# A change to a kernel

A Trainium2 kernel in raw Bass. Each change is traced through the code before it is run; then its result is given, and at the end why.

## The inputs

From the reference program:

~~~python
D_MODEL = 1024
BATCH = 1
SEQ = 256
DEPTH = 2
GRID_W = 64
CTX_LEN = 256
HEAD_DIM = 64
A_Q_HEADS = 8
A_KV_HEADS = 2
B_Q_HEADS = 8
B_KV_HEADS = 2
C_HEADS = 16
Q_BLOCK = 128
WINDOW = 128
NA_ROWS = 8
NA_COLS = 16
ROPE_THETA = 10000.0
D_FF = 2816
N_EXPERTS = 8
TOP_K = 2
D_FF_EXPERT = 3584
N_MOD = 6
EPS = 1e-6
NEG_INF = -1e30
ATTN_SCALE = HEAD_DIM ** -0.5
kernel_name = 'hybrid_dit_prefix_block'
_drawn_inputs = setup_inputs
def setup_inputs(seed: int = 0) -> dict:
    key = jax.random.key(seed)
    keys = iter(jax.random.split(key, 64))
    ne, no = (DEPTH + 1) // 2, DEPTH // 2
    in_even = (A_Q_HEADS + 2 * A_KV_HEADS + B_Q_HEADS + 2 * B_KV_HEADS) * HEAD_DIM
    mix_even = (A_Q_HEADS + B_Q_HEADS) * HEAD_DIM
    mix_odd = C_HEADS * HEAD_DIM
    def normal(shape, scale):
        return scale * jax.random.normal(next(keys), shape, jnp.float32)
    def gain(shape):
        return 1.0 + normal(shape, 0.05)
    return {
        'x': normal((BATCH, SEQ, D_MODEL), 1.0),
        'c': normal((BATCH, D_MODEL), 1.0),
        'ctx': normal((BATCH, CTX_LEN, D_MODEL), 1.0),
        'c_ctx': normal((D_MODEL,), 1.0),
        'e_w_mod': normal((ne, D_MODEL, N_MOD * D_MODEL), D_MODEL ** -0.5),
        'e_b_mod': normal((ne, N_MOD * D_MODEL), 0.02),
        'e_g_pre_mix': gain((ne, D_MODEL)),
        'e_g_post_mix': gain((ne, D_MODEL)),
        'e_g_pre_ffn': gain((ne, D_MODEL)),
        'e_g_post_ffn': gain((ne, D_MODEL)),
        'e_w_in': normal((ne, D_MODEL, in_even), D_MODEL ** -0.5),
        'e_w_out': normal((ne, mix_even, D_MODEL), mix_even ** -0.5),
        'e_g_q': gain((ne, HEAD_DIM)),
        'e_g_k': gain((ne, HEAD_DIM)),
        'e_sink': normal((ne, B_Q_HEADS), 0.5),
        'e_w_gate': normal((ne, D_MODEL, D_FF), D_MODEL ** -0.5),
        'e_w_up': normal((ne, D_MODEL, D_FF), D_MODEL ** -0.5),
        'e_w_down': normal((ne, D_FF, D_MODEL), D_FF ** -0.5),
        'o_w_mod': normal((no, D_MODEL, N_MOD * D_MODEL), D_MODEL ** -0.5),
        'o_b_mod': normal((no, N_MOD * D_MODEL), 0.02),
        'o_g_pre_mix': gain((no, D_MODEL)),
        'o_g_post_mix': gain((no, D_MODEL)),
        'o_g_pre_ffn': gain((no, D_MODEL)),
        'o_g_post_ffn': gain((no, D_MODEL)),
        'o_w_in': normal((no, D_MODEL, 3 * mix_odd), D_MODEL ** -0.5),
        'o_w_out': normal((no, mix_odd, D_MODEL), mix_odd ** -0.5),
        'o_rpb': normal((no, C_HEADS, 2 * NA_ROWS - 1, 2 * NA_COLS - 1), 0.1),
        'o_w_router': normal((no, D_MODEL, N_EXPERTS), D_MODEL ** -0.5),
        'o_w_gate': normal((no, N_EXPERTS, D_MODEL, D_FF_EXPERT), D_MODEL ** -0.5),
        'o_w_up': normal((no, N_EXPERTS, D_MODEL, D_FF_EXPERT), D_MODEL ** -0.5),
        'o_w_down': normal((no, N_EXPERTS, D_FF_EXPERT, D_MODEL), D_FF_EXPERT ** -0.5),
    }
def setup_inputs(seed=0):
    import zlib
    import numpy as np
    out = dict(_drawn_inputs(seed))
    spreads = {}
    factors = {'e_g_q': 8.0, 'e_g_k': 4.078, 'e_sink': 8.0, 'o_g_post_ffn': 2.94, 'o_rpb': 3.788}
    for name, (base, spread) in spreads.items():
        noise = np.random.default_rng([zlib.crc32(name.encode()), seed]).standard_normal(out[name].shape)
        drawn = base * np.exp(spread * noise) if base else spread * noise
        out[name] = __import__('jax').numpy.asarray(drawn.astype(out[name].dtype))
    for name, factor in factors.items():
        out[name] = (out[name] * factor).astype(out[name].dtype)
    return out
~~~

## The kernel

This version passes the check below. Parts that the changes do not touch are left out, as marked.

~~~python
from contextlib import ExitStack
import concourse.bass as bass
from concourse import mybir
import numpy as np
P = 128
D = 1024
KD = D // P
SEQ = 256
CTX = 256
TILES = (SEQ + CTX) // P
LAT_TILES = SEQ // P
GRID_W = 64
ROWS = SEQ // GRID_W
# ... lines 14 to 17 left out
EXPERTS = 8
QKV_E = 1536
GROUP_E = QKV_E // 2
QK_E = 10 * DH
HEADS_O = 16
# ... lines 23 to 26 left out
ROW_SHIFTS = 2 * ROWS - 1
# ... lines 28 to 35 left out
N = 512
SLOT = 4 * N
RAW = 6
SPLIT = 3
FFC = 256
# ... lines 41 to 43 left out
ITEM_COLS = 12
EVEN_BANKS = [(0, 1, 4, 5), (2, 3, 6, 7)]
ODD_BANKS = [(0, 1, 2, 7), (0, 1, 2, 7), (3, 4, 5, 6), (0, 1, 2, 7), (3, 4, 5, 6), (0, 1, 2, 7)]
# ... lines 47 to 63 left out
C_COL = C_ROPE + 4 * 32
C_IOTA = C_COL + GRID_W
C_TRI = C_IOTA + P
C_E8 = C_TRI + P
C_SEL = C_E8 + EXPERTS
C_ALL = C_SEL + 2
def shape_constants():
# ... lines 71 to 78 left out
    for t in range(2):
        token = t * P + i
        row, col = (token // GRID_W).astype(np.float32), (token % GRID_W).astype(np.float32)
# ... lines 82 to 95 left out
class Chain:
    def __init__(self, eng, sem):
        self.eng, self.sem, self.n = eng, sem, 0
    def add(self, ins):
        ins.then_inc(self.sem, 1)
        self.n = self.n + 1
    def wait(self):
        self.eng.wait_ge(self.sem, self.n)
def build(nc, a):
    with ExitStack() as ctx:
        def sem(name):
            return ctx.enter_context(nc.semaphore(name))
        def sems(prefix, names):
            return {n: sem(f"{prefix}_{n}") for n in names.split()}
        def sb(name, shape, dt=F32, scope=ctx):
            return scope.enter_context(nc.sbuf_tensor(name, shape, dt))
# ... lines 112 to 114 left out
        rpb_sb = sb("rpb_sb", [HEADS_O * ROW_SHIFTS, P])
        x_lat = sb("x_lat", [P, LAT_TILES, D])
        hh = sb("hh", [P, KD, N], F32R)
        hl = sb("hl", [P, KD, N], F32R)
        o_sb = sb("o_sb", [P, D])
        const = sb("const", [P, C_ALL])
        vt = sb("vt", [P, 2, 80])
        silu_c = sb("silu_c", [P, KD, 2])
        mod = sb("mod", [P, 2, N_MOD * KD, 2])
        coef_a = sb("coef_a", [P, 2, 2, KD, 2])
        coef_g = sb("coef_g", [P, 2, 2, KD, 2])
        qk_gain = sb("qk_gain", [P, 2, DH])
        sink = sb("sink", [P, 8])
# ... lines 128 to 134 stand in the diff
        neg_max = sb("neg_max", [P, 2, 8])
        sink_arg = sb("sink_arg", [P, 2, 8])
        sink_exp = sb("sink_exp", [P, 2, 8])
        exp_sum = sb("exp_sum", [P, 2, 8])
        exp_inv = sb("exp_inv", [P, 2, 8])
        with ExitStack() as even:
            x_ctx = sb("x_ctx", [P, 2, D], F32, even)
# ... lines 142 to 144 left out
            with ExitStack() as s:
                qkv = sb("qkv", [P, TILES, QKV_E], F32, s)
# ... lines 147 to 156 left out
        with ExitStack() as s:
# ... lines 158 to 160 left out
            o_bias = sb("o_bias", [P, 4, SEQ], F32, s)
            o_p = sb("o_p", [P, 2, 2, N], F32, s)
            o_pt = sb("o_pt", [P, 2, 2, N], F32, s)
        with ExitStack() as s:
            m_gate = sb("m_gate", [P, 1, D], F32, s)
            m_tmp = sb("m_tmp", [P, 2, D], F32, s)
            m_mod = sb("m_mod", [P, 2, KD, P], F32, s)
            m_acc = sb("m_acc", [P, 2, D], F32, s)
            h_hi = sb("h_hi", [P, 2, D], F32R, s)
            h_lo = sb("h_lo", [P, 2, D], F32R, s)
            m_silu = sb("m_silu", [P, 1, FFC], F32, s)
# ... lines 172 to 175 left out
            pick = sb("pick", [P, 2, P], F32R, s)
# ... lines 177 to 184 left out
            items = sb("items", [P, 7, ITEM_COLS], F32, s)
# ... lines 186 to 188 left out
            table = sb("table", [1, 16], I32, s)
        ps = ctx.enter_context(nc.psum_tensor("ps", [P, 8, N], F32))
        bias_dram = nc.dram_tensor("bias_scratch", [HEADS_O * ROW_SHIFTS, GRID_W, P], F32, kind="Internal").ap()
# ... lines 192 to 200 left out
        mods = sems("mod", "bc_hi bc_lo row turned taken")
        act_chain, dve_chain = sem("act_chain"), sem("dve_chain")
        st = sems("set", "vt silu_c vec coef0 coef1 pool")
        norms = [sems(f"norm{i}", "root xn xt t1 hi lo") for i in range(5)]
        router = sems("router", "logits back exp ex sel rank")
        gates = [sems(f"gate{i}", "bc sb") for i in range(5)]
        resids = [sems(f"resid{i}", "root x") for i in range(5)]
        gemms = [sems(f"gemm{i}", "act dve") for i in range(2)]
        ffns = [sems(f"ffn{i}", "silu h t hi lo") for i in range(3)]
        attns = [sems(f"attn{i}", "s nm p t pta ptd o osb ot oth otl") for i in range(2)]
        qk = sems("qk", "ssq root ready t act dve")
        bias = sems("bias", "rows wrote pool")
        bias_landed = [sem(f"bias_landed{i}") for i in range(4)]
        route_ready, pick_ready, gathered, ht_hi, ht_lo = (sem(n) for n in
# ... lines 215 to 217 left out
        acc_added = [sem(f"acc_added{t}") for t in range(2)]
        out_stored = sem("out_stored")
        def used(s, turns=0):
            return slot_used, turns * RAW + s + 1
        even_plan = {"groups": 2 * TILES, "even": True}
        odd_plan = {"groups": 4, "even": False}
        qkv_p = [[qkv[:, b, i * GROUP_E:i * GROUP_E + N] for i in range(2)] for b in range(2)]
        qkv_pt = [[qkv[:, 2 + b, i * GROUP_E:i * GROUP_E + N] for i in range(2)] for b in range(2)]
        def qkv_parts(n, t):
            src = ps[:, EVEN_BANKS[n % 2][t], :]
# ... lines 228 to 231 left out
            if n == 1:
                return [(qkv[:, t, N:GROUP_E], src[:, 0:256]),
                        (queries[1][:, 0], src[:, 256:512].rearrange("p (c d) -> p c d", d=DH))]
            return [(queries[1][:, 1], src[:, 0:256].rearrange("p (c d) -> p c d", d=DH)),
                    (qkv[:, t, GROUP_E + 8 * DH:QKV_E], src[:, 256:512])]
        def nkeys(plan, g):
            return N if not plan["even"] or g // 2 < LAT_TILES else CTX
        def has_sink(plan, g):
            return plan["even"] and g % 2 == 1
# ... lines 241 to 244 left out
        def qk_root():
            return qk_t[:, 9, 64:104]
        def attention_mod(at):
            return MIX_MODS + QK_MODS + at // 2
# ... lines 249 to 255 stand in the diff
                    mod_copy(attention_mod(at) - 1, 7)
                if at < pairs:
                    g, n = at // 4, nkeys(plan, at // 4)
                    act.wait_ge(s["nm"], at + 1)
                    if at >= 2:
                        act.wait_ge(s["t"], at - 1)
                    for i in range(2):
                        h = 2 * (at % 4) + i
                        ins = act.activation(buf(p, at % 2, i)[:, 0:n], ps[:, 2 * (at % 2) + i, 0:n], ACT.Exp,
                                             bias=neg_max[:, g % 2, h:h + 1], accum_out=exp_sum[:, g % 2, h:h + 1])
                    if has_sink(plan, g):
# ... lines 267 to 272 stand in the diff
                    act.activation(buf(pt, (at - 1) % 2, 0)[:, 0:n], ps[:, 4, 0:n], ACT.Copy).then_inc(s["pta"], 1)
                for half in range(2):
                    t = turned_out(at, half, pairs)
                    if t is not None:
                        act.wait_ge(s["ot"], 2 * t + half + 1)
                        act.activation(hh[:, 4 * half:4 * half + 4, t * P:(t + 1) * P],
                                       ps[:, 7, :].rearrange("p (k n) -> p k n", n=P), ACT.Copy).then_inc(s["oth"], 1)
                if plan["even"] and at < pairs:
                    split_to(mod_slot(MIX_MODS + QK_MODS) + at + 2)
        block = ctx.enter_context(nc.Block())
        @block.sync
        def _(sp):
            sp.dma_start(const[:], a["constants"]).then_inc(const_loaded, 16)
            for layer, rows in (("e", vrow0), ("o", vrow1)):
                sp.dma_start(rows[0:48, :], a[f"{layer}_b_mod"].rearrange("o (r p) -> (o r) p", p=P)).then_inc(vec_loaded, 16)
                for i, g in enumerate(("pre_mix", "post_mix", "pre_ffn", "post_ffn")):
                    sp.dma_start(rows[48 + 8 * i:56 + 8 * i, :],
                                 a[f"{layer}_g_{g}"].rearrange("o (r p) -> (o r) p", p=P)).then_inc(vec_loaded, 16)
            sp.dma_start(vrow0[80:88, :], a["c"].rearrange("o (r p) -> (o r) p", p=P)).then_inc(vec_loaded, 16)
            sp.dma_start(vrow0[88:96, :], a["c_ctx"].rearrange("(r p) -> r p", p=P)).then_inc(vec_loaded, 16)
            sp.dma_start(x_lat[:], a["x"].rearrange("o (t p) d -> p (o t) d", p=P)).then_inc(x_loaded, 16)
            sp.dma_start(x_ctx[:], a["ctx"].rearrange("o (t p) d -> p (o t) d", p=P)).then_inc(x_loaded, 16)
            def fill(s, pairs, turns=0):
                before = s - RAW
                if before >= 0:
                    sp.wait_ge(lo_ready, turns * RAW + before + 1)
                for dst, src in pairs:
                    sp.dma_start(dst, src).then_inc(raw_landed[s % RAW], 16)
            def fill_projection(s, w, n, half):
                dst = raw[:, s % RAW, :].rearrange("p (k n) -> p k n", n=N)
                src = w.rearrange("o (k p) n -> p (o k) n", p=P)[:, 4 * half:4 * half + 4, n * N:(n + 1) * N]
# ... lines 304 to 313 left out
            def swiglu_stream(first, chunks, wg, wu, wd, expert_k, expert_b, item_turns):
                def gu(s, kk, turns, j):
                    for half in range(2):
                        dst = raw[:, (s + half) % RAW, :].rearrange("p (k n) -> p k n", n=N)
# ... lines 318 to 320 left out
                def down(s, kk, turns, j):
                    dst = raw[:, s % RAW, :].rearrange("p (b n) -> p b n", n=D)
# ... lines 323 to 348 left out
            with sp.Fori(0, EXPERTS - 1) as i:
                swiglu_stream(MOE_S, CHUNKS_O, og, ou, od, i * KD, i * (D_FFE // P), i * turns_per_item)
            sp.wait_ge(route_ready, 1)
            n_items = sp.value_load(table[0:1, ITEM_COLS:ITEM_COLS + 1], min_val=EXPERTS, max_val=EXPERTS + 3)
            with sp.Fori(EXPERTS - 1, n_items) as i:
                e = sp.value_load(table[0:1, bass.ds(i, 1)], min_val=0, max_val=EXPERTS - 1)
                swiglu_stream(MOE_S, CHUNKS_O, og, ou, od, e * KD, e * (D_FFE // P), i * turns_per_item)
# ... lines 356 to 364 stand in the diff
            pool.memset(eps[:], EPS).then_inc(st["pool"], 1)
            pool.memset(rpb_sb[:], 0.0).then_inc(st["pool"], 1)
            for i, name in enumerate(("e_g_q", "e_g_k")):
                pool.dma_start(qk_gain[:, i, :], bass.AP(a[name].tensor, 0, [[0, P], [1, DH]])).then_inc(misc_loaded, 16)
            pool.dma_start(sink[:], bass.AP(a["e_sink"].tensor, 0, [[0, P], [1, 8]])).then_inc(misc_loaded, 16)
            pool.dma_start(w_router[:], a["o_w_router"].rearrange("o (k p) e -> p (o k) e", p=P)).then_inc(misc_loaded, 16)
            pool.wait_ge(st["pool"], 3)
            for h in range(HEADS_O):
                r0 = NA_ROWS - ROWS
                pool.dma_start(rpb_sb[h * ROW_SHIFTS:(h + 1) * ROW_SHIFTS, GRID_W - NA_COLS:GRID_W - NA_COLS + RPB_W],
                               a["o_rpb"][0, h, r0:r0 + ROW_SHIFTS, :]).then_inc(bias["rows"], 16)
            pool.wait_ge(bias["rows"], 16 * HEADS_O)
            n_rows = HEADS_O * ROW_SHIFTS
            pool.dma_start(bass.AP(bias_dram.tensor, 0, [[GRID_W * P, n_rows], [P, GRID_W], [1, P]]),
                           bass.AP(rpb_sb, 0, [[P, n_rows], [0, GRID_W], [1, P]])).then_inc(bias["wrote"], 16)
            pool.wait_ge(bias["wrote"], 16)
            def mask_unit(u):
                pool.wait_ge(bias_landed[u % 4], 32 * (u // 4 + 1))
                v = o_bias[:, u % 4, :].rearrange("p (k c) -> p k c", c=GRID_W)
# ... lines 384 to 403 stand in the diff
            ahead = [0]
            def hi(s, turns=0):
                act.wait_ge(raw_landed[s % RAW], turns * 32 + 32 * (s // RAW + 1))
                if s >= SPLIT:
                    act.wait_ge(*used(s - SPLIT, turns))
                act.activation(whi[:, s % SPLIT, :], raw[:, s % RAW, :], ACT.Copy).then_inc(hi_ready, 1)
            def split_to(s):
# ... lines 411 to 416 left out
            def mod_copy(c, bank):
# ... lines 418 to 420 left out
                act.activation(mod_row[:, c % 2, :], ps[:, bank, :], ACT.Copy).then_inc(mods["row"], 1)
            def rms(src, col, signal):
                chain.wait()
                chain.add(act.activation(o_sb[:], src, ACT.Square, accum_out=ssq[:, col:col + 1]))
# ... lines 425 to 430 stand in the diff
                        act.wait_ge(x_ready[0], x_ready[1] + i - i0 + 1)
                    rms(x_tile(t), 4 + i, m["root"])
            def norm_hi(m, tiles, mod_tile, i0=0, dst=None):
                for i, t in enumerate(tiles, i0):
                    if dst is None:
                        act.wait_ge(m["t1"], i + 1)
                        act.activation(hh[:, :, t * P:(t + 1) * P], mod_tile[:, i % 2], ACT.Copy).then_inc(m["hi"], 1)
                    else:
                        act.wait_ge(router["back"], i + 1)
                        act.activation(dst[:, i, :], ps[:, 2 + 2 * i:4 + 2 * i, :].rearrange("p b n -> p (b n)"),
                                       ACT.Copy).then_inc(m["hi"], 1)
            def gate(g, dst, rows=(0,), banks=(6, 4)):
                for n, (j, bank) in enumerate(zip(rows, banks)):
                    act.wait_ge(g["bc"], n + 1)
                    act.activation(dst[:, j, :], bank_pair(bank), ACT.Copy).then_inc(g["sb"], 1)
# ... lines 446 to 449 left out
            def swiglu(f, first, m_tiles, silu, hth):
                def silu_chunk(kk, turns):
                    act.wait_ge(*used(first + (3 * kk if kk else 1), turns))
                    act.activation(silu[:], ps[:, 0:m_tiles, 0:FFC], ACT.Silu).then_inc(f["silu"], 1)
# ... lines 454 to 484 left out
            act.activation(silu_c[:], ps[:, 0, 80:96].rearrange("p (j k) -> p k j", j=2), ACT.Silu).then_inc(st["silu_c"], 1)
# ... lines 486 to 490 left out
            for c in range(MIX_MODS):
                split_to(mod_slot(c) + 3)
                mod_copy(c, c % 2)
                split_to(mod_slot(c) + 4)
            norm_hi(norms[0], range(TILES), f_mod)
            for n in range(3):
                split_to(WIN0_S + 2 * n + 3)
                for t in range(2):
                    act.wait_ge(*used(WIN0_S + 2 * n + 1))
                    for dst, src in qkv_parts(n, t):
                        ins = act.activation(dst, src, ACT.Copy)
                    ins.then_inc(gemms[0]["act"], 1)
                split_to(WIN0_S + 2 * n + 4)
            spread_conditioning()
            split_to(mod_slot(MIX_MODS) + 3)
            act.wait_ge(qk["ssq"], 1)
            act.activation(qk_root(), qk_ssq(), ACT.Sqrt, scale=1.0 / DH, bias=eps[:, 0:1]).then_inc(qk["root"], 1)
            for c in range(MIX_MODS, MIX_MODS + QK_MODS):
# ... lines 509 to 521 stand in the diff
            def gates_and_roots():
                gate(gates[1], f_gate, (0,), (6,))
                gate(gates[2], f_gate, (1,), (4,))
                norm_roots(norms[2], (2, 3), x_ready=(resids[0]["x"], 2))
            swiglu_all(ffns[0], FFA_S, 2, CHUNKS_E, f_silu, f_hth, 0, gates_and_roots,
                       lambda: norm_hi(norms[2], (2, 3), f_mod))
            resid_roots(resids[1], 2, lambda i: used(FFB_S - 1), lambda i: bank_pair(3 + 2 * i))
            swiglu_all(ffns[1], FFB_S, 2, CHUNKS_E, f_silu, f_hth, 0,
                       lambda: norm_roots(norms[3], (0, 1), x_ready=(resids[1]["x"], 0)),
                       lambda: norm_hi(norms[3], (0, 1), f_mod))
            ahead[0] = WIN1_S + 2
# ... lines 533 to 538 stand in the diff
                    act.wait_ge(*used(WIN1_S + 2 * n + 1))
                    src = ps[:, ODD_BANKS[n][b], :]
                    if n < 2:
                        ins = act.activation(o_q[:, 4 * n + b, :], src[:, 0:SEQ], ACT.Copy, scale=SCALE)
                    elif n < 4:
                        ins = act.activation(o_k[:, 4 * (n - 2) + b, :], src, ACT.Copy)
                    else:
                        ins = act.activation(o_v[:, b, (n - 4) * N:(n - 3) * N], src, ACT.Copy)
# ... lines 547 to 571 stand in the diff
                def put_turn():
                    act.wait_ge(put_turned, i + 1)
                    act.activation(put_t[:].rearrange("p t n -> p (t n)"), ps[:, 4, 0:2 * P], ACT.Copy).then_inc(put_t_ready, 1)
                swiglu_all(ffns[2], MOE_S, 1, CHUNKS_O, m_silu, m_hth, i * (ITEM_SLOTS // RAW), after_second=put_turn)
                ht(i + 1)
                act.wait_ge(*used(MOE_S + ITEM_SLOTS - 1, i * (ITEM_SLOTS // RAW)))
                act.activation(m_y, ps[:, 2:4, :].rearrange("p b n -> p (b n)"), ACT.Copy).then_inc(y_copied, 1)
            resid_roots(resids[4], 2, lambda i: (acc_added[i], n_items + 2), lambda i: m_acc[:, i, :])
        @block.vector
        def _(dve):
            chain = Chain(dve, dve_chain)
            ahead = [0]
            def lo(s, turns=0):
# ... lines 585 to 587 left out
            def split_to(s):
# ... lines 589 to 598 left out
            def mod_take(c, bank):
                layer, n, m = c // (MODS // 2), c % (MODS // 2), mods
                dve.wait_ge(m["turned"], c + 1)
                src = ps[:, bank, 0:8].rearrange("p (b j) -> p b j", j=2)
                dve.tensor_tensor(mod[:, layer, 4 * n:4 * n + 4, :], src,
                                  vt[:, layer, 4 * n:4 * n + 4].unsqueeze(2).to_broadcast([P, 4, 2]), ALU.add).then_inc(m["taken"], 1)
            def coefficients(layer, i, norm=True, gate=True):
                ready = st[f"coef{layer}"]
                if norm:
                    pre = vt[:, layer, 48 + 16 * i:56 + 16 * i].unsqueeze(2).to_broadcast([P, KD, 2])
                    dve.scalar_tensor_tensor(coef_a[:, layer, i], mod[:, layer, 8 * (1 + 3 * i):8 * (2 + 3 * i)], 1.0, pre,
                                             ALU.add, ALU.mult).then_inc(ready, 1)
                if gate:
                    post = vt[:, layer, 56 + 16 * i:64 + 16 * i].unsqueeze(2).to_broadcast([P, KD, 2])
                    dve.tensor_tensor(coef_g[:, layer, i], mod[:, layer, 8 * (2 + 3 * i):8 * (3 + 3 * i)], post,
                                      ALU.mult).then_inc(ready, 1)
            def norm_parts(m, tiles, layer, which, xn, mod_tile, banks, i0=0, dst=None):
                def scale(i):
                    dve.wait_ge(m["root"], i + 1)
                    chain.add(dve.reciprocal(rstd[:, 4 + i:5 + i], root[:, 4 + i:5 + i]))
                    chain.wait()
                    if i >= 2:
                        dve.wait_ge(m["xt"], i - 1)
                    dve.tensor_scalar(xn[:, i % 2, :], x_tile(tiles[i - i0]), rstd[:, 4 + i:5 + i], None,
                                      ALU.mult).then_inc(m["xn"], 1)
                def modulate(i):
                    j = 0 if tiles[i - i0] < LAT_TILES else 1
                    dve.wait_ge(m["xt"], i + 1)
                    if i >= 2 and dst is None:
                        dve.wait_ge(m["hi"], i - 1)
                        dve.wait_ge(m["lo"], i - 1)
                    for k in range(KD):
                        ins = dve.tensor_scalar(mod_tile[:, i % 2, k, :],
                                                ps[:, banks[i % len(banks)] + k // 4, (k % 4) * P:(k % 4 + 1) * P],
                                                coef_a[:, layer, which, k, j:j + 1], mod[:, layer, 24 * which + k, j:j + 1],
                                                ALU.mult, ALU.add)
                    ins.then_inc(m["t1"], 1)
                def split(i):
                    t = tiles[i - i0]
                    dve.wait_ge(m["hi"], i + 1)
                    if dst is None:
                        dve.tensor_tensor(hl[:, :, t * P:(t + 1) * P], mod_tile[:, i % 2],
                                          hh[:, :, t * P:(t + 1) * P].bitcast(F32), ALU.subtract).then_inc(m["lo"], 1)
                    else:
                        dve.tensor_tensor(dst[1][:, i, :], bank_pair(2 + 2 * i),
                                          dst[0][:, i, :].bitcast(F32), ALU.subtract).then_inc(m["lo"], 1)
                return scale, modulate, split
            def norm_ffn(m, tiles, layer, which, i0=0):
                scale, modulate, split = norm_parts(m, tiles, layer, which, f_tmp, f_mod, (3, 5), i0)
# ... lines 648 to 655 left out
            def resid(r, tiles, g, y_of, gate_tile, tmp, i0=0):
                for i, t in enumerate(tiles, i0):
                    dve.wait_ge(r["root"], i + 1)
                    chain.add(dve.reciprocal(rstd[:, i:i + 1], root[:, i:i + 1]))
                    chain.wait()
# ... lines 661 to 664 left out
                    chain.wait()
                    dve.tensor_tensor(x_tile(t), x_tile(t), tmp[:, i % 2, :], ALU.add).then_inc(r["x"], 1)
            def swiglu_body(f, first, m_tiles, silu, h, hth, htl):
                def body(kk, turns, between=None):
# ... lines 669 to 672 left out
                    dve.tensor_tensor(h[:], silu[:], ps[:, 0:m_tiles, FFC:N], ALU.mult).then_inc(f["h"], 1)
# ... lines 674 to 678 left out
                    dve.tensor_tensor(htl[:, kk % 2].rearrange("p b n -> p (b n)"), ps[:, m_tiles, 0:cols],
                                      hth[:, kk % 2].rearrange("p b n -> p (b n)").bitcast(F32),
                                      ALU.subtract).then_inc(f["lo"], 1)
# ... lines 682 to 694 left out
            def attention(s, plan, p, pt):
                pairs = 4 * plan["groups"]
                for at in range(pairs + 6):
                    if at < pairs:
# ... lines 699 to 703 left out
                        if has_sink(plan, g):
                            chain.add(ins)
                            chain.wait()
                            chain.add(dve.tensor_tensor(nm, nm, neg_sink[:, h:h + 2], ALU.min))
                            chain.wait()
                            ins = dve.tensor_tensor(sink_arg[:, g % 2, h:h + 2], nm, sink[:, h:h + 2], ALU.add)
                        ins.then_inc(s["nm"], 1)
                    if 1 <= at <= pairs:
                        n = nkeys(plan, (at - 1) // 4)
                        dve.wait_ge(s["t"], at)
                        dve.tensor_copy(buf(pt, (at - 1) % 2, 1)[:, 0:n], ps[:, 5, 0:n]).then_inc(s["ptd"], 1)
# ... lines 715 to 717 left out
                    if last >= 0 and last % 4 == 3 and last < pairs:
# ... lines 719 to 721 left out
                        if has_sink(plan, g):
                            chain.add(dve.tensor_tensor(total, total, sink_exp[:, g % 2, :], ALU.add))
                            chain.wait()
# ... lines 725 to 728 left out
                        chain.wait()
                        dve.tensor_tensor(o_sb[:, (g % 2) * N:(g % 2 + 1) * N].rearrange("p (h d) -> p h d", d=DH),
                                          ps[:, 6, :].rearrange("p (h d) -> p h d", d=DH),
                                          exp_inv[:, g % 2, :].unsqueeze(2).to_broadcast([P, 8, DH]),
                                          ALU.mult).then_inc(s["osb"], 1)
# ... lines 734 to 752 left out
            scale, modulate, split = norm_parts(norms[0], range(TILES), 0, 0, f_tmp, f_mod, (2, 4, 6, 2))
# ... lines 754 to 784 left out
            chain.wait()
# ... lines 786 to 788 left out
            ins.then_inc(qk["ssq"], 1)
# ... lines 790 to 792 left out
            for t in range(TILES):
                split_to(mod_slot(MIX_MODS + t) + 3)
                v = qkv[:, t, 0:QK_E].rearrange("p (h d) -> p h d", d=DH)
                chain.wait()
                chain.add(dve.tensor_tensor(v, v, qk_inv[:, 10 * t:10 * t + 10].unsqueeze(2).to_broadcast([P, 10, DH]), ALU.mult))
                chain.wait()
# ... lines 799 to 805 left out
                chain.wait()
                for g in range(2 if t < LAT_TILES else 0):
# ... lines 808 to 814 left out
                    chain.wait()
# ... lines 816 to 824 left out
            for i in range(1, 10, 2):
                dve.wait_ge(qk["t"], i + 1)
                dve.tensor_scalar(qk_t[:, i, :], ps[:, 1 + i % 6, :], SCALE if i % 5 < 4 else 1.0, None,
                                  ALU.mult).then_inc(qk["dve"], 1)
# ... lines 829 to 835 left out
            scale, modulate, split = norm_parts(norms[1], (0, 1), 0, 1, f_tmp, f_mod, (0, 2))
# ... lines 837 to 849 left out
            scales, modulates = norm_ffn(norms[3], (2, 3), 1, 0, 2)
            scales()
            for n in range(6):
                split_to(WIN1_S + 2 * n + 3)
                for b in range(2, 4):
                    dve.wait_ge(*used(WIN1_S + 2 * n + 1))
                    src = ps[:, ODD_BANKS[n][b], :]
                    if n < 2:
                        ins = dve.tensor_scalar(o_q[:, 4 * n + b, :], src[:, 0:SEQ], SCALE, None, ALU.mult)
                    elif n < 4:
                        ins = dve.tensor_copy(o_k[:, 4 * (n - 2) + b, :], src)
                    else:
                        ins = dve.tensor_copy(o_v[:, b, (n - 4) * N:(n - 3) * N], src)
                    ins.then_inc(gemms[1]["dve"], 1)
                if n == 0:
                    modulates()
                split_to(WIN1_S + 2 * n + 4)
# ... lines 867 to 879 stand in the diff
            chain.wait()
            for t in range(2):
                chain.add(dve.max(top[:, t, :], logits[:, t, :]))
            chain.wait()
# ... lines 884 to 886 left out
            chain.wait()
# ... lines 888 to 890 left out
            chain.wait()
            chain.add(dve.reciprocal(gw[:, :, 2:3], gw[:, :, 2:3]))
            chain.wait()
            chain.add(dve.tensor_tensor(gw[:, :, 3:4], gw[:, :, 1:2], gw[:, :, 2:3], ALU.mult))
            for t in range(2):
                chain.add(dve.tensor_scalar(hot[:, t, 0, :], e8, top_f[:, t, 0:1], None, ALU.is_equal))
                chain.wait()
                dve.scalar_tensor_tensor(items[:, 2 + t, 0:EXPERTS], e8, top_f[:, t, 1:2], hot[:, t, 0, :], ALU.is_equal,
                                         ALU.add).then_inc(router["sel"], 1)
                chain.add(dve.tensor_scalar(hot[:, t, 1, :], e8, top_f[:, t, 1:2], gw[:, t, 3:4], ALU.is_equal, ALU.mult))
# ... lines 901 to 912 stand in the diff
                chain.add(dve.tensor_tensor(over[:, step + 1, 4:12], over[:, step, 4:12], over[:, step, 4 - d:12 - d], ALU.add))
            for j in range(4):
                chain.wait()
                chain.add(dve.scalar_tensor_tensor(over_hot[:, j, :], over[:, 3, 4:12], float(j + 1), over[:, 0, 4:12],
                                                   ALU.is_equal, ALU.mult))
                chain.wait()
                chain.add(dve.tensor_tensor(over_tmp[:], items[:, :, 0:EXPERTS],
                                            over_hot[:, j, :].unsqueeze(1).to_broadcast([P, 7, EXPERTS]), ALU.mult))
                chain.wait()
                chain.add(dve.tensor_reduce(items[:, :, EXPERTS + j], over_tmp[:], AX_X, ALU.add))
            chain.wait()
            chain.add(dve.tensor_scalar(items[:, 0:2, EXPERTS:ITEM_COLS], items[:, 0:2, EXPERTS:ITEM_COLS], float(P), None,
                                        ALU.subtract))
# ... lines 926 to 945 stand in the diff
                    dve.wait_ge(scattered, i * 2 + t + 1)
                    dve.wait_ge(acc_added[t], i + 1)
                    dve.tensor_tensor(m_acc[:, t, :], m_acc[:, t, :], ps[:, 4 + 2 * t:6 + 2 * t, :].rearrange("p b n -> p (b n)"),
                                      ALU.add).then_inc(acc_added[t], 1)
            with dve.Fori(0, n_items) as i:
                def in_head():
                    add_scattered(i)
                    for t in range(2):
                        dve.tensor_scalar(put[:, t, :], iota, items[:, t, bass.ds(i, 1)], items[:, 4 + t, bass.ds(i, 1)],
                                          ALU.is_equal, ALU.mult).then_inc(put_ready, 1)
                    make_pick(i + 1)
                swiglu_all(ffns[2], MOE_S, 1, CHUNKS_O, m_silu, m_h, m_hth, m_htl, i * (ITEM_SLOTS // RAW), after_first=in_head)
                ht(i + 1)
            add_scattered(n_items)
            resid(resids[4], (0, 1), ((gates[4]["sb"], 1),), lambda i: m_acc[:, i, :], m_gate, m_tmp)
        @block.tensor
        def _(pe):
# ... lines 963 to 984 left out
            def mod_turn(c, bank):
                pe.wait_ge(mods["row"], c + 1)
# ... lines 987 to 998 left out
            def norm(m, n, banks, xn, i0=0):
                for i in range(i0, i0 + n):
                    pe.wait_ge(m["xn"], i + 1)
                    before = [b for b in range(i) if banks[b % len(banks)] == banks[i % len(banks)]]
                    if before:
                        pe.wait_ge(m["t1"], before[-1] + 1)
                    for k in range(KD):
                        ins = pe.transpose(ps[:, banks[i % len(banks)] + k // 4, (k % 4) * P:(k % 4 + 1) * P],
                                           xn[:, i % 2, k * P:(k + 1) * P], ident)
                    ins.then_inc(m["xt"], 1)
            def broadcast_gate(g, layer, which, streams, bank=6):
                for n, j in enumerate(streams):
                    for k in range(KD):
                        ins = pe.matmul(ps[:, bank - 2 * n + k // 4, (k % 4) * P:(k % 4 + 1) * P],
                                        coef_g[:, layer, which, k, j:j + 1].to_broadcast([P, P]), ident,
                                        start=True, stop=True)
                    ins.then_inc(g["bc"], 1)
# ... lines 1016 to 1030 left out
            def swiglu(f, first, m_tiles, chunks, h, hth, htl, y_bank, item_turns=0, after_first=None, after_second=None,
# ... lines 1032 to 1051 left out
                def down(kk, s, turns, start=False, stop=False):
                    use(s, turns)
                    pe.wait_ge(f["hi"], turns * 2 + kk + 1)
                    pe.wait_ge(f["lo"], turns * 2 + kk + 1)
# ... lines 1056 to 1086 left out
            def attention(s, plan, p, pt):
                pairs = 4 * plan["groups"]
                def scores(at):
# ... lines 1090 to 1092 left out
                    for i in range(2):
# ... lines 1094 to 1106 left out
                        else:
# ... lines 1108 to 1110 left out
                            pe.wait_ge(bias["pool"], 2 * at + i + 1)
# ... lines 1112 to 1174 left out
                pe.wait_ge(s["otl"], plan["groups"])
# ... lines 1176 to 1193 left out
            pe.wait_ge(qk["ready"], TILES)
            for i in range(10):
# ... lines 1196 to 1198 left out
                for t in range(TILES):
                    src = qkv[:, t, GROUP_E * g + P * c:GROUP_E * g + P * (c + 1)]
# ... lines 1201 to 1207 left out
            pe.wait_ge(gates[0]["sb"], 2)
            project(WOUT0_S, 2, range(TILES), lambda n, t: 2 * t + n)
            norm(norms[1], 2, (0, 2), f_tmp)
            def ffn_gates():
                pe.wait_ge(resids[0]["x"], TILES)
                broadcast_gate(gates[1], 0, 1, (0,))
                broadcast_gate(gates[2], 0, 1, (1,), 4)
            def norm_context():
                pe.wait_ge(gates[1]["sb"], 1)
                pe.wait_ge(gates[2]["sb"], 1)
# ... lines 1218 to 1220 left out
            swiglu(ffns[1], FFB_S, 2, CHUNKS_E, f_h, f_hth, f_htl, 3, tok0=SEQ, tile_ready=norms[2]["lo"],
                   after_turn=lambda: norm(norms[3], 2, (3, 5), f_tmp), y_free=(norms[3]["t1"], 2))
            pe.wait_ge(norms[3]["lo"], 2)
            for n in range(6):
                if n == 1:
                    norm(norms[3], 2, (3, 5), f_tmp, 2)
                if n == 2:
                    pe.wait_ge(norms[3]["lo"], TILES)
# ... lines 1229 to 1245 left out
                                              k == 0, k == KD - 1)
                    ins.then_inc(slot_used, 1)
            pe.wait_ge(gemms[1]["act"], 12)
            pe.wait_ge(gemms[1]["dve"], 12)
            attention(attns[1], odd_plan, o_p, o_pt)
# ... lines 1251 to 1257 stand in the diff
                for k in range(KD):
# ... lines 1259 to 1268 stand in the diff
            pe.matmul(ps[:, 6, 16:24], tri, sel[0], start=True, stop=True)
            pe.matmul(ps[:, 6, 24:32], ones[:], sel[0], start=True, stop=False)
            pe.matmul(ps[:, 6, 24:32], tri, sel[1], start=False, stop=True)
            pe.matmul(ps[:, 6, 32:40], ones[:], sel[0], start=True, stop=False)
            pe.matmul(ps[:, 6, 32:40], ones[:], sel[1], start=False, stop=True).then_inc(router["rank"], 1)
            def gather(i):
                pe.wait_ge(pick_ready, i * 2 + 2)
                for part, src in enumerate((h_hi, h_lo)):
                    for k in range(KD):
                        for t in range(2):
                            ins = pe.matmul(ps[:, 4 + 2 * part + k // 4, (k % 4) * P:(k % 4 + 1) * P],
                                            src[:, t, k * P:(k + 1) * P], pick[:, t, :], start=(t == 0), stop=(t == 1))
# ... lines 1281 to 1286 stand in the diff
            def scatter(i):
                pe.wait_ge(y_copied, i + 1)
                pe.wait_ge(put_t_ready, i + 1)
                for t in range(2):
# ... lines 1291 to 1293 left out
            with pe.Fori(0, n_items) as i:
                pe.wait_ge(ht_hi, i + 1)
                pe.wait_ge(ht_lo, i + 1)
                def turn_put():
                    pe.wait_ge(put_ready, i * 2 + 2)
                    pe.wait_ge(acc_added[0], i + 2)
# ... lines 1300 to 1302 left out
                def gather_next():
                    pe.wait_ge(acc_added[1], i + 2)
# ... lines 1305 to 1308 left out
            pe.wait_ge(ht_hi, n_items + 1)
            pe.wait_ge(ht_lo, n_items + 1)
# ... lines 1311 to 1329 left out
~~~

## The check

Each version is built for the chip and then run in the instruction-level simulator with its race detector on. The run must end, and the outputs must be finite and agree with the reference within bounds. A version can fail by a data race, a semaphore race, a deadlock, NaN or inf, wrong values, a read of memory that it has not written, or a refusal by the build. The simulator fills memory that was never written with NaN and refuses most reads of bytes that still belong to an earlier tile. The race detector takes semaphore waits and drains, with what follows from them, as order. Queue order serves between TensorE's matmuls and transposes, except in the row-tile case below; on another engine it does not order a compute instruction's write after an earlier compute instruction's read, whatever the distance. It also counts as data races, when nothing orders them, two engines on one PSUM bank and 32-partition quadrant, reads included; two matmuls from different row tiles of one tiling mode into one bank and quadrant; and two Pool instructions in which different Q7 cores both read or both write the same 16 partitions, the cores being counted from each operand's start partition. A wait on an engine's compute instruction covers its earlier compute instructions. Most reads of SBUF or PSUM bytes last written under another tensor's name are refused, padding included.

## Change 1, to the kernel above

~~~diff
--- before.py
+++ after.py
@@ -128,7 +128,7 @@
         neg_sink = sb("neg_sink", [P, 8])
         ones = sb("ones", [P, P])
         eps = sb("eps", [P, 1])
-        ssq = sb("ssq", [P, 8])
+        ssq = sb("ssq", [P, 9])
         root = sb("root", [P, 8])
         rstd = sb("rstd", [P, 8])
         w_router = sb("w_router", [P, KD, EXPERTS])
@@ -249,7 +249,7 @@
         def turned_out(at, half, pairs):
             last = at - 3 - 2 * half
             return last // 8 if 0 <= last < pairs and last % 8 == 7 else None
-        def attention_act(act, s, plan, p, pt, mod_copy, split_to):
+        def attention_act(act, s, plan, p, pt, mod_copy, split_to, load_bias):
             pairs = 4 * plan["groups"]
             for at in range(pairs + 6):
                 if plan["even"] and 2 <= at <= pairs and at % 2 == 0:
@@ -267,6 +267,9 @@
                         h = 2 * (at % 4)
                         ins = act.activation(sink_exp[:, g % 2, h:h + 2], sink_arg[:, g % 2, h:h + 2], ACT.Exp)
                     ins.then_inc(s["p"], 1)
+                    if not plan["even"] and at + 2 < pairs:
+                        load_bias(2 * at + 4)
+                        load_bias(2 * at + 5)
                 if 1 <= at <= pairs:
                     n = nkeys(plan, (at - 1) // 4)
                     act.wait_ge(s["t"], at)
@@ -356,9 +359,10 @@
             for ahead in range(2):
                 dst = raw[:, (MOE_S + ahead) % RAW, :].rearrange("p (k n) -> p k n", n=N)
                 fill(MOE_S + ahead, [(dst[:, 0:2], og[:, 0:2, 0:N]), (dst[:, 2:4], og[:, 2:4, 0:N])], n_items * turns_per_item)
-            sp.wait_ge(resids[4]["x"], 2)
-            sp.dma_start(a["out"].rearrange("o (t p) d -> p (o t) d", p=P), x_lat[:]).then_inc(out_stored, 16)
-            sp.wait_ge(out_stored, 16)
+            for t in range(LAT_TILES):
+                sp.wait_ge(resids[4]["x"], t + 1)
+                sp.dma_start(a["out"].rearrange("o (t p) d -> p (o t) d", p=P)[:, t, :], x_lat[:, t, :]).then_inc(out_stored, 16)
+            sp.wait_ge(out_stored, 16 * LAT_TILES)
         @block.gpsimd
         def _(pool):
             pool.memset(ones[:], 1.0).then_inc(st["pool"], 1)
@@ -384,20 +388,8 @@
                 m = bass.AP(const, C_COL, [[C_ALL, P], [0, ROWS], [1, GRID_W]])
                 pool.tensor_tensor(v, v, m, ALU.add).then_inc(bias["pool"], 1)
             pool.wait_ge(const_loaded, 16)
-            pool.wait_ge(norms[3]["lo"], TILES)
             for u in range(2 * HEADS_O):
-                t, h = u // HEADS_O, u % HEADS_O
-                if u >= 4:
-                    pool.wait_ge(attns[1]["s"], (u - 4) // 2 + 1)
-                for r2 in range(2):
-                    row = 2 * t + r2
-                    src = bass.AP(bias_dram.tensor, (h * ROW_SHIFTS + ROWS - 1 - row) * GRID_W * P + GRID_W - 1,
-                                  [[P - 1, GRID_W], [GRID_W * P, ROWS], [1, GRID_W]])
-                    pool.dma_start(o_bias[r2 * GRID_W:(r2 + 1) * GRID_W, u % 4, :].rearrange("p (k c) -> p k c", c=GRID_W),
-                                   src).then_inc(bias_landed[u % 4], 16)
-                if u >= 1:
-                    mask_unit(u - 1)
-            mask_unit(2 * HEADS_O - 1)
+                mask_unit(u)
         @block.scalar
         def _(act):
             chain = Chain(act, act_chain)
@@ -425,6 +417,17 @@
                 chain.wait()
                 act.activation(root[:, col:col + 1], ssq[:, col:col + 1], ACT.Sqrt, scale=1.0 / D,
                                bias=eps[:, 0:1]).then_inc(signal, 1)
+            def load_bias(u):
+                t, h = u // HEADS_O, u % HEADS_O
+                for r2 in range(2):
+                    row = 2 * t + r2
+                    src = bass.AP(bias_dram.tensor, (h * ROW_SHIFTS + ROWS - 1 - row) * GRID_W * P + GRID_W - 1,
+                                  [[P - 1, GRID_W], [GRID_W * P, ROWS], [1, GRID_W]])
+                    act.dma_start(o_bias[r2 * GRID_W:(r2 + 1) * GRID_W, u % 4, :].rearrange("p (k c) -> p k c", c=GRID_W),
+                                  src).then_inc(bias_landed[u % 4], 16)
+            def load_table(func):
+                chain.wait()
+                chain.add(act.activation(ssq[:, 8:9], eps[:], func))
             def norm_roots(m, tiles, i0=0, x_ready=None):
                 for i, t in enumerate(tiles, i0):
                     if x_ready is not None:
@@ -509,13 +512,15 @@
                 split_to(mod_slot(c) + 3)
                 mod_copy(c, 7 * (c % 2))
                 split_to(mod_slot(c) + 4)
+            load_table(ACT.Exp)
             for i in range(0, 10, 2):
                 act.wait_ge(qk["t"], i + 1)
                 act.activation(qk_t[:, i, :], ps[:, 1 + i % 6, :], ACT.Copy,
                                scale=SCALE if i % 5 < 4 else 1.0).then_inc(qk["act"], 1)
-            attention_act(act, attns[0], even_plan, qkv_p, qkv_pt, mod_copy, split_to)
+            attention_act(act, attns[0], even_plan, qkv_p, qkv_pt, mod_copy, split_to, load_bias)
             gate(gates[0], f_gate, (0, 1))
             split_to(WOUT0_S + 5)
+            load_table(ACT.Sqrt)
             resid_roots(resids[0], TILES, lambda i: used(WOUT0_S + 3), lambda i: bank_pair(2 * i))
             norm_roots(norms[1], (0, 1), x_ready=(resids[0]["x"], 0))
             norm_hi(norms[1], (0, 1), f_mod)
@@ -533,6 +538,7 @@
             resid_roots(resids[2], 2, lambda i: used(WIN1_S - 1), lambda i: bank_pair(3 + 2 * i))
             split_to(WIN1_S + 2)
             norm_roots(norms[3], (2, 3), 2, (resids[2]["x"], 0))
+            load_table(ACT.Exp)
             for n in range(6):
                 split_to(WIN1_S + 2 * n + 3)
                 for b in range(2):
@@ -547,25 +553,30 @@
                     ins.then_inc(gemms[1]["act"], 1)
                 if n == 0:
                     norm_hi(norms[3], (2, 3), f_mod, 2)
+                if n == 3:
+                    act.wait_ge(bias["wrote"], 16)
+                    act.wait_ge(norms[3]["lo"], TILES)
+                    for u in range(4):
+                        load_bias(u)
                 split_to(WIN1_S + 2 * n + 4)
-            attention_act(act, attns[1], odd_plan, o_p, o_pt, mod_copy, split_to)
+            attention_act(act, attns[1], odd_plan, o_p, o_pt, mod_copy, split_to, load_bias)
             gate(gates[3], m_gate)
             split_to(WOUT1_S + 5)
+            load_table(ACT.Sqrt)
             resid_roots(resids[3], 2, lambda i: used(WOUT1_S + 3), lambda i: bank_pair(2 * i))
             norm_roots(norms[4], (0, 1), x_ready=(resids[3]["x"], 0))
             norm_hi(norms[4], (0, 1), m_mod, dst=h_hi)
-            gate(gates[4], m_gate, (0,), (0,))
             act.wait_ge(router["exp"], 1)
             act.activation(gw[:, :, 1:2], gw[:, :, 0:1], ACT.Exp).then_inc(router["ex"], 1)
             def ht(i):
                 act.wait_ge(gathered, i + 1)
                 act.activation(hh[:, :, 0:P], ps[:, 4:6, :].rearrange("p b (k n) -> p (b k) n", n=P), ACT.Copy).then_inc(ht_hi, 1)
             ht(0)
+            gate(gates[4], m_gate, (0,), (0,))
             act.wait_ge(acc_added[0], 1)
             act.activation(m_y, m_acc[:, 0, :], ACT.Copy).then_inc(y_copied, 1)
             act.activation(put_t[:].rearrange("p t n -> p (t n)"), m_acc[:, 0, 0:2 * P], ACT.Copy).then_inc(put_t_ready, 1)
-            chain.add(act.activation(m_silu[:], m_acc[:, 0:1, 0:FFC], ACT.Silu))
-            chain.wait()
+            load_table(ACT.Silu)
             act.wait_ge(route_ready, 1)
             n_items = act.value_load(table[0:1, ITEM_COLS:ITEM_COLS + 1], min_val=EXPERTS, max_val=EXPERTS + 3)
             with act.Fori(0, n_items) as i:
@@ -867,13 +878,11 @@
             attention(attns[1], odd_plan, o_p, o_pt)
             split_to(WOUT1_S + 5)
             resid(resids[3], (0, 1), ((gates[3]["sb"], 1),), lambda i: bank_pair(2 * i), m_gate, m_tmp)
-            scale, modulate, split = norm_parts(norms[4], (0, 1), 1, 1, m_tmp, m_mod, (0, 0), dst=(h_hi, h_lo))
+            scale, modulate, split = norm_parts(norms[4], (0, 1), 1, 1, m_tmp, m_mod, (0, 4), dst=(h_hi, h_lo))
             scale(0)
             scale(1)
             modulate(0)
             modulate(1)
-            split(0)
-            split(1)
             e8 = const[:, C_E8:C_SEL]
             dve.wait_ge(router["logits"], 2)
             chain.add(dve.tensor_copy(logits[:], ps[:, 6, 0:16].rearrange("p (t e) -> p t e", e=EXPERTS)))
@@ -901,12 +910,28 @@
                 chain.wait()
                 chain.add(dve.scalar_tensor_tensor(items[:, 4 + t, 0:EXPERTS], hot[:, t, 0, :], gw[:, t, 2:3], hot[:, t, 1, :],
                                                    ALU.mult, ALU.add))
-            chain.add(dve.tensor_copy(items[:, 6, 0:EXPERTS], e8))
+            split(0)
+            split(1)
             chain.add(dve.memset(over[:], 0.0))
             dve.wait_ge(router["rank"], 1)
             chain.add(dve.tensor_copy(items[:, 0:2, 0:EXPERTS], ps[:, 6, 16:32].rearrange("p (t e) -> p t e", e=EXPERTS)))
+            iota = const[:, C_IOTA:C_TRI]
+            def make_pick(i):
+                for t in range(2):
+                    ins = dve.tensor_scalar(pick[:, t, :], iota, items[:, t, bass.ds(i, 1)], items[:, 2 + t, bass.ds(i, 1)],
+                                            ALU.is_equal, ALU.mult)
+                    ins.then_inc(pick_ready, 1)
+            def ht(i):
+                dve.wait_ge(ht_hi, i + 1)
+                dve.tensor_copy(hl[:, :, 0:P], ps[:, 6:8, :].rearrange("p b (k n) -> p (b k) n", n=P)).then_inc(ht_lo, 1)
             chain.wait()
             chain.add(dve.tensor_scalar(over[:, 0, 4:12], ps[:, 6, 32:40], float(P), None, ALU.is_gt))
+            chain.wait()
+            make_pick(0)
+            for t in range(2):
+                dve.memset(m_acc[:, t, :], 0.0).then_inc(acc_added[t], 1)
+            chain.add(dve.tensor_copy(items[:, 6, 0:EXPERTS], e8))
+            chain.wait()
             for step in range(3):
                 chain.wait()
                 d = 1 << step
@@ -926,20 +951,8 @@
             chain.add(dve.tensor_copy(table[0:1, 0:ITEM_COLS], items[0:1, 6, :]))
             dve.tensor_scalar(table[0:1, ITEM_COLS:ITEM_COLS + 1], over[0:1, 3, 11:12], float(EXPERTS), None,
                               ALU.add).then_inc(route_ready, 1)
-            iota = const[:, C_IOTA:C_TRI]
-            def make_pick(i):
-                for t in range(2):
-                    ins = dve.tensor_scalar(pick[:, t, :], iota, items[:, t, bass.ds(i, 1)], items[:, 2 + t, bass.ds(i, 1)],
-                                            ALU.is_equal, ALU.mult)
-                    ins.then_inc(pick_ready, 1)
-            def ht(i):
-                dve.wait_ge(ht_hi, i + 1)
-                dve.tensor_copy(hl[:, :, 0:P], ps[:, 6:8, :].rearrange("p b (k n) -> p (b k) n", n=P)).then_inc(ht_lo, 1)
-            make_pick(0)
             dve.wait_ge(gathered, 1)
             ht(0)
-            for t in range(2):
-                dve.memset(m_acc[:, t, :], 0.0).then_inc(acc_added[t], 1)
             n_items = dve.value_load(table[0:1, ITEM_COLS:ITEM_COLS + 1], min_val=EXPERTS, max_val=EXPERTS + 3)
             def add_scattered(i):
                 for t in range(2):
@@ -1251,7 +1264,7 @@
             broadcast_gate(gates[3], 1, 0, (0,))
             project(WOUT1_S, 2, range(LAT_TILES), lambda n, t: 2 * t + n)
             m = norms[4]
-            norm(m, 2, (0, 0), m_tmp)
+            norm(m, 2, (0, 4), m_tmp)
             pe.wait_ge(misc_loaded, 64)
             for i in range(2):
                 pe.wait_ge(m["t1"], i + 1)
@@ -1259,10 +1272,10 @@
                     ins = pe.matmul(ps[:, 6, 8 * i:8 * i + 8], m_mod[:, i, k, :], w_router[:, k, :],
                                     start=(k == 0), stop=(k == KD - 1))
                 ins.then_inc(router["logits"], 1)
+            for i in range(2):
                 for k in range(KD):
                     ins = pe.transpose(ps[:, 2 + 2 * i + k // 4, (k % 4) * P:(k % 4 + 1) * P], m_mod[:, i, k, :], ident)
                 ins.then_inc(router["back"], 1)
-            broadcast_gate(gates[4], 1, 1, (0,), 0)
             pe.wait_ge(router["sel"], 2)
             tri = const[:, C_TRI:C_E8]
             sel = [items[:, 2 + t, 0:EXPERTS] for t in range(2)]
@@ -1281,6 +1294,7 @@
                 ins.then_inc(gathered, 1)
             pe.wait_ge(m["lo"], 2)
             gather(0)
+            broadcast_gate(gates[4], 1, 1, (0,), 0)
             pe.wait_ge(gates[4]["sb"], 1)
             pe.wait_ge(route_ready, 1)
             n_items = pe.value_load(table[0:1, ITEM_COLS:ITEM_COLS + 1], min_val=EXPERTS, max_val=EXPERTS + 3)
~~~

### Trace

**Step 1. Hunks in order.**
- `ssq` grows from `[P, 8]` to `[P, 9]`.
- `attention_act` takes `load_bias`. On the odd plan it calls it for units `2 * at + 4` and `2 * at + 5` after the increment of `s["p"]`.
- The output store becomes two DMAs on `out_stored`.
- Pool loses the `norms[3]["lo"]` wait, the `attns[1]["s"]` waits and the bias DMAs, and keeps `mask_unit(u)` for u = 0..31.
- ACT gains `load_bias` (`o_bias`, `bias_landed`), `load_table` (`ssq[:, 8:9]`, `eps`, chain) and its calls. At n = 3 it loads units 0..3.
- ACT's `gate(gates[4])` moves behind `ht(0)`, and the Silu warm-up into `m_silu` goes.
- DVE: `norms[4]` banks become (0, 4). `split` moves behind the selection, `make_pick(0)` and the `m_acc` memsets move up, and the `items[:, 6]` copy moves down.
- PE: norm banks are (0, 4), both logits groups precede the back transposes, and the gate 4 broadcast follows `gather(0)`.

**Step 2. `ssq` and `load_table`.** The call is `chain.wait()` and then `act.activation(ssq[:, 8:9], eps[:], func)`, with `[P, 1]` to `[P, 1]` in SBUF. Could `eps` be unwritten? Pool memsets it at the start, and earlier ACT roots already read it as bias. Could two writes of column 8 race? Each call first waits for the full chain count, so the previous one has completed. The Silu call has no wait behind it, but nothing reads column 8, and the next `rms` opens with `chain.wait()`. Growth is four bytes per partition before any padding.

**Step 3. Bias unit coverage.** `pairs` is 16. Units 0..3 load at n = 3. At at = 0 units 4 and 5 load, at at = 7 units 18 and 19, at at = 13 units 30 and 31. At at = 14, `at + 2 < pairs` is false. All 32 units load once. Each adds 2 × 16 to its slot, and the mask waits for `32 * (u // 4 + 1)`: unit 18 in slot 2 waits for 160, after units 2, 6, 10, 14 and 18. The counts agree.

**Step 4. Is a slot overwritten too early?** At at = 7 the DMA writes slots 2 and 3, last holding units 14 and 15. Their reader is the PE in scores(7), behind `bias["pool"]` of 15 and 16. ACT has passed `act.wait_ge(s["nm"], at + 1)`, here 8, and that DVE result is computed from the finished scores. The order runs Pool mask, PE read, DVE, ACT, DMA. It also keeps unit 18's increments from arriving before Pool's wait for unit 14 is met, so no intermediate sum can satisfy a wait wrongly. The lines of DVE's own wait on `s["s"]` are left out, but the hunk does not touch them.

**Step 5. First loads, and the removed Pool wait.** `o_bias` overlays freed memory of the even scope, which the old `norms[3]["lo"]` wait protected. ACT now has `act.wait_ge(norms[3]["lo"], TILES)` before `load_bias(0)`, plus `bias["wrote"]` at 16 for the DRAM table. Can ACT stall there? DVE calls `modulates()` at n = 0, and its `hi` input comes from ACT's `norm_hi` at n = 0. PE wants the same value at n = 2. It arrives before n = 3 and nothing cycles. Pool cannot touch `o_bias` before `bias_landed[0]` reaches 32, which follows ACT's wait.

**Step 6. Legality and progress of the ACT DMAs.** They are plain float32 copies with no cast or accumulate; the Trainium skill's DMA page assigns plain transfers to SP or ACT. The destination starts at partition 0 or 64 and steps partitions only in dim 0. For progress, scores(at + 2) need units loaded in ACT's iteration at. They also reuse banks `2 * (at % 2)`, which ACT's exponential at must have read, and the load is issued straight after that exponential. No new cycle forms.

**Step 7. Output store.** `resids[4]["x"]` rises to 1 after tile 0's final add and to 2 after tile 1's. The first DMA reads only `x_lat[:, 0, :]` while DVE writes tile 1. The sole wait on `out_stored` is for 32, the full sum of both DMAs.

**Step 8. Banks 4 and 5 for `norms[4]`.** The transposes of tile 1 now go to banks 4 and 5 with no `t1` wait. Earlier readers are ACT's `pt` copy from bank 4 and DVE's from bank 5. PE waits for `m["xn"]`, which DVE gives after ACT's roots, and both signals come later than those reads. `modulate(1)` reads 4 and 5. The back transposes of tile 1 overwrite them, but only after PE passed `t1 >= 2` for the logits. Back 0 goes to banks 2 and 3, whose residual readers finished before `xn`. While DVE copies the logits from bank 6, PE is in banks 2..5. ACT may read 2 and 3 while PE writes 4 and 5. No bank is shared.

**Step 9. Moved `split`.** DVE reaches the selection after `router["ex"]`. ACT gives it after `norm_hi`, which needs only `back` at 1 and 2, and PE raises those before waiting for `sel`. Then `split` finds `hi` at 2 and reads banks 2..5, while PE's rank matmuls write bank 6. Both engines advance.

**Step 10. Early `make_pick(0)`.** It reads `items[:, t, 0:1]` and `items[:, 2 + t, 0:1]`. The first pair is a chain copy from `ps[:, 6, 16:32]`. The second carries only `router["sel"]`, but a later chained DVE instruction has been waited for, and by the stated check that covers earlier ones. Could `gather(0)` overwrite bank 6 before DVE is done with ranks? `over[:, 0, 4:12]` is read from `ps[:, 6, 32:40]`, then `chain.wait()` stands before `make_pick(0)`, and PE waits for `pick_ready` 2. Everything afterwards uses SBUF. Banks 4 and 5 are released by `m["lo"]` 2.

Later writes to `items` touch row 6 or columns 8..11, never column 0 of rows 0..3, so no write follows an unwaited read there. The e8 copy is followed by `chain.wait()` before `over_tmp` reads row 6. The subtraction of P changes columns from 8 on, so pick 0 gets the same values.

**Step 11. `m_acc` and gate 4.** The memsets come after the rank wait, long after odd attention released the overlaid bytes. ACT still waits for `acc_added[0]`, and its writes of `m_y` and `put_t` still follow `gathered`. The definition of `m_y` is left out.

The gate broadcast writes banks 0 and 1 after `gather(0)`. Their last reader was `modulate(0)`, covered by `t1`. Meanwhile ACT reads 4 and 5 and DVE 6 and 7. ACT's gate write of `m_gate` follows the DVE use in `resids[3]`, and PE waits for `gates[4]["sb"]` before the loop. ACT does `ht(0)` first, needing only the gather that PE issues first, so there is no circular wait. Without the warm-up, `m_silu` is first written by `silu_chunk`, before its DVE use.

**Step 12. Weighing.** The riskiest new access is the ACT-issued DMA into a reused `o_bias` slot, closed by `act.wait_ge(s["nm"], at + 1)`. Next is `gather(0)` into bank 6, closed by PE's wait for `pick_ready` 2, whose increments come after the `chain.wait()` ahead of `make_pick(0)`. No fault was found. The remaining doubt lies in aliases among the left-out lines, so the forecast is that the version will pass.

Verdict before the run: it passes the check (chance of passing: 88 in 100).

### Result

The version failed with a data race.

~~~text
RaceCondition: Single-core race (core 0)
READ(table) without proper synchronization with prior op WRITE(table) which is DVE instruction #693, but this READ is only synchronized with DVE instructions through #690.
Prior Instruction I-3488 : DVE TensorScalarPtr out=[dt.int32@table_set+12:[[16, 1], [1, 1]]] in=[dt.float32@over_set+47:[[48, 1], [1, 1]], 8] op0=AluOpType.add reverse0=False op1=AluOpType.bypass reverse1=False apply_transpose=False is_tensor_scalar_addr=False is_scalar_tensor_tensor=False is_tensor_tensor_scan=False negate_second_output=False  update:S[route_ready]++1
Current Instruction I-3493 : DVE TensorLoad out=[R[DVE_tmp_load_table_3492]] in=[dt.int32@table_set+12:[[16, 1], [1, 1]]] 
~~~

## Why change 1 failed

Another version passed the same check. Against the failing version:

~~~diff
--- before.py
+++ after.py
@@ -953,6 +953,8 @@
                               ALU.add).then_inc(route_ready, 1)
             dve.wait_ge(gathered, 1)
             ht(0)
+            chain.wait()
+            dve.wait_ge(route_ready, 1)
             n_items = dve.value_load(table[0:1, ITEM_COLS:ITEM_COLS + 1], min_val=EXPERTS, max_val=EXPERTS + 3)
             def add_scattered(i):
                 for t in range(2):
~~~

The message names a DVE pair. The write is `dve.tensor_scalar(table[0:1, ITEM_COLS:ITEM_COLS + 1], ...)`, which raises `route_ready`. The read is `n_items = dve.value_load(...)` on the same queue. DVE is synchronised with itself only through #690, and the write is #693, so #691 to #693 are not waited for.

In the passing kernel `make_pick(0)` stood after the table write. PE's `gather(0)` waits for `pick_ready` at 2, and DVE waits for `gathered` at 1. That wait covered the picks and, by the check's rule, every earlier DVE instruction, the table write included. The change puts `make_pick(0)` before the write, so `gathered` and `ht_hi` no longer follow it. Queue order does not stand in for a wait; this rule is the check's.

`dve.wait_ge(route_ready, 1)` orders the pair and cures it. The added `chain.wait()` covers the trailing chained writes, which the message does not name.

On a chip, the Vector page says same-engine order does not make a read-after-write safe, but it measured one intervening DVE op as removing the stale read, and the copy of `ht(0)` intervenes. For the register load, a wrong `n_items` is possible but not settled; not run.

The trace in hindsight. No step visited the write and `value_load` of `table` on DVE. Step 10, "Early `make_pick(0)`", checked what the moved picks read and what `gather(0)` overwrites, but assumed that nothing depended on the picks' old place. Its "Everything afterwards uses SBUF" is also too wide: `ht(0)` reads `ps[:, 6:8, :]`, although that read follows `gathered`.

The removed and added lines show the loss. Listing the waits between the `route_ready` write and `dve.value_load` leaves `dve.wait_ge(gathered, 1)` and the `ht_hi` wait in `ht(0)`. Tracing both back reaches `pick_ready` at 2, now raised before the write. ACT and PE each wait for `route_ready` before their own `value_load`; DVE has no such wait. Step 12 ranked the `chain.wait()` ahead of `make_pick(0)` as protection without asking what the move of `make_pick(0)` exposed.

To carry over. When a signalling instruction moves earlier on its queue, list the writes it used to follow, and check that each later same-engine read of them, register loads included, does not rely on a round trip through that signal.
